# A change to a kernel

A Trainium2 kernel in raw Bass. Each change is traced through the code before it is run; then its result is given, and at the end why.

## The inputs

From the reference program:

~~~python
D_MODEL = 1024
BATCH = 1
SEQ = 512
DEPTH = 1
D_MIX = D_MODEL
CONV_CH = D_MIX // 2
CONV_GROUPS = 8
CONV_K = 3
ATT_HEADS = 8
ATT_W = D_MIX - CONV_CH
HEAD_DIM = ATT_W // ATT_HEADS
Q_BLOCK = 128
PROJ_COLS = 3 * CONV_CH + 3 * ATT_W + ATT_HEADS
PEER_HEADS = 8
N_KEYS = 128
N_EXPERTS = N_KEYS * N_KEYS
PEER_TOPK = 16
D_KEY = 256
TOKEN_CHUNK = 128
EPS = 1e-6
kernel_name = "hymba_conv_fox_peer_adaln_block"
_drawn_inputs = setup_inputs
def setup_inputs(seed: int = 0) -> dict:
    key = jax.random.key(seed)
    ks = jax.random.split(key, 17)
    nrm = jax.random.normal
    f32 = jnp.float32
    return {
        "x": nrm(ks[0], (BATCH, SEQ, D_MODEL), f32),
        "c": nrm(ks[1], (BATCH, D_MODEL), f32),
        "w_ada": nrm(ks[2], (DEPTH, D_MODEL, 6 * D_MODEL), f32) * (0.5 * D_MODEL ** -0.5),
        "b_ada": 0.01 * nrm(ks[3], (DEPTH, 6 * D_MODEL), f32),
        "norm1_g": 1.0 + 0.02 * nrm(ks[4], (DEPTH, D_MODEL), f32),
        "w_in": nrm(ks[5], (DEPTH, D_MODEL, PROJ_COLS), f32) * D_MODEL ** -0.5,
        "b_fgate": jax.random.uniform(ks[6], (DEPTH, ATT_HEADS), f32, 1.0, 4.0),
        "conv_w": nrm(ks[7], (DEPTH, CONV_K, CONV_CH), f32) * CONV_K ** -0.5,
        "q_norm_g": 1.0 + 0.02 * nrm(ks[8], (DEPTH, HEAD_DIM), f32),
        "k_norm_g": 1.0 + 0.02 * nrm(ks[9], (DEPTH, HEAD_DIM), f32),
        "w_out": nrm(ks[10], (DEPTH, D_MIX, D_MODEL), f32) * D_MIX ** -0.5,
        "norm2_g": 1.0 + 0.02 * nrm(ks[11], (DEPTH, D_MODEL), f32),
        "w_peer_q": nrm(ks[12], (DEPTH, D_MODEL, PEER_HEADS * D_KEY), f32) * D_MODEL ** -0.5,
        "sub_keys_1": nrm(ks[13], (DEPTH, N_KEYS, D_KEY // 2), f32) * (D_KEY // 2) ** -0.5,
        "sub_keys_2": nrm(ks[14], (DEPTH, N_KEYS, D_KEY // 2), f32) * (D_KEY // 2) ** -0.5,
        "expert_u": nrm(ks[15], (DEPTH, N_EXPERTS, D_MODEL), f32) * D_MODEL ** -0.5,
        "expert_v": nrm(ks[16], (DEPTH, N_EXPERTS, D_MODEL), f32) * 0.5,
    }
def setup_inputs(seed=0):
    import zlib
    import numpy as np
    out = dict(_drawn_inputs(seed))
    spreads = {}
    factors = {'b_ada': 3.659,
     'norm1_g': 4.715,
     'q_norm_g': 64.0,
     'k_norm_g': 64.0,
     'norm2_g': 39.632,
     'b_fgate': 16.799}
    for name, (base, spread) in spreads.items():
        noise = np.random.default_rng([zlib.crc32(name.encode()), seed]).standard_normal(out[name].shape)
        drawn = base * np.exp(spread * noise) if base else spread * noise
        out[name] = __import__('jax').numpy.asarray(drawn.astype(out[name].dtype))
    for name, factor in factors.items():
        out[name] = (out[name] * factor).astype(out[name].dtype)
    return out
~~~

## The kernel

This version passes the check below. Parts that the changes do not touch are left out, as marked.

~~~python
from contextlib import ExitStack
import concourse.bass as bass
from concourse import mybir
F32 = mybir.dt.float32
F32R = mybir.dt.float32r
BF16 = mybir.dt.bfloat16
U32 = mybir.dt.uint32
ALU = mybir.AluOpType
ACT = mybir.ActivationFunctionType
AX = mybir.AxisListType
P = 128
D = 1024
T = 512
DK = D // P
TT = T // P
HEADS = 8
HD = 64
CT = 4
# ... lines 19 to 22 left out
LOWEST = -3.0e38
MASKED = -1.0e30
RING = 4
LINE = 1024
AREA = 107 * 1024 + 256
C_V, C_Q, C_CONV, C_OUT, C_PEER, C_U, C_E = 0, 4, 12, 24, 32, 48, 176
ADA = 48
LATE_PARTS = (2, 4, 5, 3)
HEAD_TILES = (0, 3, 3, 2, 3, 3, 2, 3)
OUT_TILES = (2, 2, 2, 2, 2, 2, 1, 0)
# ... lines 33 to 35 left out
QW = D // QUARTERS
# ... lines 37 to 42 left out
HALF = T // 2
PAIR = TT // 2
ROWS = 8
SPLIT = D // 2
COEFS = 4
# ... lines 48 to 61 left out
DECAY_RING = 3
SM_C, SM_BADA, SM_G1, SM_G2, SM_CW, SM_GQ, SM_GK, SM_BF = 0, 8, 56, 64, 72, 84, 85, 86
SM_N = SM_BF + 1
def build(nc, x_t, small, w_fg, sub_keys, w_ada, w_front, out_t):
# ... lines 66 to 68 left out
    with ExitStack() as ctx:
        def sb(name, shape, dt):
            return ctx.enter_context(nc.sbuf_tensor(name, shape, dt))
        def sem(name):
            return ctx.enter_context(nc.semaphore(name))
        mod = sb("mod", [P, ADA], F32)
        stat = sb("stat", [P, 2, 4, TT], F32)
# ... lines 76 to 81 left out
        identb = sb("identb", [P, P], BF16)
        maskb = sb("maskb", [P, P], BF16)
# ... lines 84 to 87 left out
        ahi = sb("ahi", [P, DK, T], F32R)
        alo = sb("alo", [P, DK, T], F32R)
# ... lines 90 to 94 left out
        gqs = sb("gqs", [P, 1], F32)
# ... lines 96 to 98 left out
        def at(name, kib, shape, dt):
            n = 4 if dt != BF16 else 2
            for d in shape[1:]:
                n *= d
            assert area + kib * 1024 + n <= area + AREA, (name, area, kib, n)
            return nc.alloc_sbuf_tensor_at(name, shape, dt, offset=int(area + kib * 1024))
        ada1 = at("ada1", 0, [P, 2 * DK, D], F32)
        adasum1 = at("adasum1", 66, [P, QUARTERS, 2 * QW], F32)
        wfg = at("wfg", 60, [P, D], F32)
        wfg_hi = at("wfg_hi", 0, [P, D], F32R)
        wfg_lo = at("wfg_lo", 4, [P, D], F32R)
        fz = at("fz", 56, [HEADS, 6, T], F32)
        qsq_hi = at("qsq_hi", 8, [P, 2, T], F32R)
        qsq_lo = at("qsq_lo", 12, [P, 2, T], F32R)
        head_ones_r = at("head_ones_r", 16, [P, P], F32R)
        yhi = at("yhi", 0, [P, DK, T], F32R)
        ylo = at("ylo", 16, [P, DK, T], F32R)
        q_of = [at(f"q_of{h}", (32, 34, 36, 38, 81.25, 101.25, 103.25, 105.25)[h], [P, T], F32) for h in range(HEADS)]
        kn = at("kn", 40, [P, CT, T], F32)
        vt = at("vt", 48, [P, TT, T], F32)
        probs = [[at(f"probs{b}_{q}", 56 + 5 * b + q * (q + 1) / 4, [P, (q + 1) * P], F32) for q in range(TT)]
                 for b in range(2)]
        probs_t = [[at(f"probs_t{b}_{k}", (66 + (0, 2, 3.5, 4.5)[k], (14, 77, 30, 78.5)[k])[b], [P, T - k * P], F32)
                    for k in range(TT)] for b in range(2)]
        decay = at("decay", 71, [P, DECAY_RING, T], F32)
        zbuf = at("zbuf", 79, [P, T + 2], F32)
        neg_f = at("neg_f", 68, [HEADS, T], F32)
# ... lines 126 to 133 left out
        diag = at("diag", 62, [P, TT, P], F32)
# ... lines 135 to 144 left out
        top_v = at("top_v", 30, [P, TT, 2 * PH, TOPK], F32)
        top_i = at("top_i", 34, [P, TT, 2 * PH, TOPK], U32)
# ... lines 147 to 157 left out
        esum = at("esum", 101.5, [P, 2, TT * PH], F32)
# ... lines 159 to 181 left out
        root = sb("root", [P, 2, TT], F32)
        ps = ctx.enter_context(nc.psum_tensor("ps", [P, 8, 512], F32))
# ... lines 184 to 187 left out
        norm_sums = ps[:, 2, 0:TT]
# ... lines 189 to 203 left out
        sums = [ps[:, 4:6, :].rearrange("p b n -> p (b n)"), ps[:, 7, :]]
# ... lines 205 to 209 left out
        def dense_turned(pair):
            return ps[:, 2 * (pair % 2) + pair // 2, :]
        raw_loaded = [sem(f"raw_loaded{s}") for s in range(RING)]
        hi_ready = sem("hi_ready")
        lo_ready = sem("lo_ready")
        chunk_used = sem("chunk_used")
        small_in = sem("small_in")
        x_in = [sem(f"x_in{half}") for half in range(2)]
        wfg_in = sem("wfg_in")
        keys_in = sem("keys_in")
        consts = sem("consts")
        exp_c = sem("exp_c")
        silu_ready = sem("silu_ready")
        ada1_in = [sem(f"ada1_in{k}") for k in range(2 * DK)]
        ada1_summed = sem("ada1_summed")
        ada1_done = sem("ada1_done")
        ada2_in = [sem(f"ada2_in{k}") for k in range(ADA_RING)]
        ada2_used = sem("ada2_used")
# ... lines 228 to 245 left out
        alo_first_ready = sem("alo_first_ready")
        alo_ready = sem("alo_ready")
        wfg_hi_ready = sem("wfg_hi_ready")
        wfg_lo_ready = sem("wfg_lo_ready")
        v_taken = sem("v_taken")
        fg_done = sem("fg_done")
# ... lines 252 to 258 stand in the diff
        head_ones_ready = sem("head_ones_ready")
        qss_ready = sem("qss_ready")
        qstd_ready = sem("qstd_ready")
        qk_ready = sem("qk_ready")
        decay_stored = sem("decay_stored")
        decay_in = [sem(f"decay_in{d}") for d in range(DECAY_RING)]
        logits_done = sem("logits_done")
        logits_taken = sem("logits_taken")
        max_ready = sem("max_ready")
        exp_ready = sem("exp_ready")
        probs_ready = sem("probs_ready")
        pt_done = sem("pt_done")
# ... lines 271 to 314 left out
        turned = sem("turned")
        out_done = sem("out_done")
        dense_done = sem("dense_done")
        dense_taken = [sem(f"dense_taken{t}") for t in range(PAIR)]
        out_ready = sem("out_ready")
        stored = sem("stored")
# ... lines 321 to 327 stand in the diff
        def chunks_to_take(h):
            return [before - 1] if h == 0 else step_chunks(h - 1)
        def head_tiles(h):
            return range(sum(HEAD_TILES[:h]), sum(HEAD_TILES[:h + 1]))
        def out_tiles(j):
            first = sum(HEAD_TILES) + sum(OUT_TILES[:j])
            return range(first, first + OUT_TILES[j])
        def lo_parts(n, k):
            return (alo_first_ready, alo_ready)[n], k + 1
        def conv_bank(n):
            return (6, 5)[n] if n < before else n % 2
        def conv_taken(n):
            return ((cgate_ready, z_ready, yconv_ready)[n % 3], n // 3 + 1)
# ... lines 341 to 350 left out
        def _(sp):
            def load(c, slot, lo_before):
                if lo_before is not None:
                    sp.wait_ge(lo_ready, lo_before)
                sp.dma_start(raw[:, slot, :], w_front[c]).then_inc(raw_loaded[slot], 16)
            def load_slab(g, j, slot, lo_before):
                sp.wait_ge(lo_ready, lo_before)
                some = w_front[bass.ds(g * RING + C_U, RING), :, 2 * j * P:2 * (j + 1) * P]
                sp.dma_start(raw[:, slot, :].rearrange("p (c n) -> p c n", c=RING), some.rearrange("c p n -> p c n"))\
                  .then_inc(raw_loaded[slot], 16)
            def load_again(e, s):
                if isinstance(e, int) and e < POOL_LO + RING:
                    sp.wait_ge(lo_ready, C_E + e - RING + 1)
                else:
                    sp.wait_ge(u_lo_ready, e - (POOL_LO + RING - 1))
                sp.dma_start(raw[:, s % RING, :], w_front[C_U + e]).then_inc(raw_loaded[s % RING], 16)
            def values_load(e, s):
                if not isinstance(e, int) or e >= RING:
                    if not whole(e - RING):
                        sp.wait_ge(values_ready, halves_left(e - RING))
                    sp.wait_ge(value_lo_ready, e - (RING - 1))
                sp.dma_start(values_in[:, s % RING, :], w_front[C_E + e]).then_inc(values_loaded[s % RING], 16)
            def load_front(c):
                load(c, c % RING, c - RING + 1 if c >= RING else None)
            sp.dma_start(sm[:, :], small).then_inc(small_in, 16)
            for half in range(2):
                some = slice(half * DK // 2, (half + 1) * DK // 2)
                sp.dma_start(xt[:, some, :], x_t[:, some, :]).then_inc(x_in[half], 16)
            def ada_rows(k, part):
                return w_ada[k * P:(k + 1) * P, part * D:(part + 1) * D]
            for q in range(QUARTERS):
                for j in range(DK // 2):
                    for part in range(2):
                        first = part * D + q * QW
                        some = w_ada[2 * j * P:(2 * j + 2) * P, first:first + QW].rearrange("(k p) c -> p k c", k=2)
                        sp.dma_start(ada_pair(q, j)[:, :, part, :], some).then_inc(ada1_in[q * DK // 2 + j], 16)
                load_front(q)
            for c in range(RING, 2 * RING - 1):
                load_front(c)
            sp.wait_ge(ada1_done, QUARTERS)
            sp.dma_start(wfg[:, :], w_fg).then_inc(wfg_in, 16)
            sp.dma_start(keys[:, :, :], sub_keys).then_inc(keys_in, 16)
# ... lines 393 to 399 stand in the diff
                if c == C_Q + RING + 4:
                    sp.wait_ge(neg_f_ready, 1)
                    sp.dma_start(decay_dram, neg_f[:, :]).then_inc(decay_stored, 16)
            sp.wait_ge(decay_stored, 16)
            for h in range(DECAY_RING):
                decay_load(h)
            sp.wait_ge(qk_ready, 2 * CT)
            def ada_load(a):
                if a >= ADA_RING:
                    sp.wait_ge(ada2_used, a - ADA_RING + 1)
                sp.dma_start(ada2[:, a % ADA_RING, :], ada_rows(a % DK, LATE_PARTS[a // DK]))\
                  .then_inc(ada2_in[a % ADA_RING], 16)
            for h in range(HEADS):
                tiles = head_tiles(h)
                if 1 <= h <= HEADS - DECAY_RING:
                    decay_load(h + DECAY_RING - 1)
                for a in tiles[:ADA_RING]:
                    ada_load(a)
                for n in step_chunks(h):
                    load_front(C_CONV + n + RING)
# ... lines 420 to 429 left out
            def u_step(e, q, s, again=None):
# ... lines 431 to 434 left out
                if s == RING - 1:
                    for t in range(PAIR):
                        sp.wait_ge(gelu_done, e + 2 + t)
                        sp.dma_start(gelu_dram[t, :, q, :], gelus[t]).then_inc(gelu_stored[t], 16)
            def gate_store(b, buf):
                sp.wait_ge(scat_added, 8 * b + 10)
# ... lines 441 to 452 left out
            def gate_load(g, buf):
                sp.dma_start(gates[:, buf, :, :], gate_dram[g]).then_inc(gate_in[buf], 16)
            for e in range(U_C, NK):
                u_step(e, e // RING, e % RING, again=e - (NK - 7) if e >= NK - 7 else None)
                if e == U_C + 10:
                    for b in range(2):
                        sp.wait_ge(gate_stored[b], 16 * (BLOCKS // 2 + 1))
# ... lines 460 to 463 left out
            def v_step(e, s, chunk=True, values=True, group=None):
# ... lines 465 to 468 left out
                if group is not None:
                    sp.wait_ge(prod_ready, e + 1)
# ... lines 471 to 475 left out
            for n, j in enumerate(DENSE_ORDER):
                sp.wait_ge(out_ready, DK + n + 1)
                sp.dma_start(out_t[j * P:(j + 1) * P, :], xt[:, j, :]).then_inc(stored, 16)
            sp.wait_ge(stored, 16 * DK)
        @block.gpsimd
        def _(pool):
            g = nc.gpsimd
            g.memset(ones[:, :], 1.0).then_inc(consts, 1)
            g.memset(ident[:, :], 0.0).then_inc(consts, 1)
            g.memset(identb[:, :], 0.0).then_inc(consts, 1)
            g.memset(head_ones[:, :], 0.0).then_inc(consts, 1)
            g.memset(maskb[:, :], 0.0).then_inc(consts, 1)
            g.memset(zbuf[:, 0:2], 0.0).then_inc(consts, 1)
            g.iota(iota_key[:, :], [[1, NK]], base=0, channel_multiplier=0,
                   allow_small_or_imprecise_dtypes=True).then_inc(consts, 1)
            g.iota(iota_slot[:, :], [[1, TOPK]], base=0, channel_multiplier=0,
                   allow_small_or_imprecise_dtypes=True).then_inc(consts, 1)
            pool.wait_ge(consts, 8)
            g.affine_select(out=ident[:, :], in_=ident[:, :], compare_op=ALU.not_equal, fill=1.0, base=0,
                            pattern=[[-1, P]], channel_multiplier=1).then_inc(consts, 1)
            g.affine_select(out=identb[:, :], in_=identb[:, :], compare_op=ALU.not_equal, fill=1.0, base=0,
                            pattern=[[-1, P]], channel_multiplier=1).then_inc(consts, 1)
            g.affine_select(out=maskb[:, :], in_=maskb[:, :], compare_op=ALU.is_ge, fill=MASKED, base=0,
                            pattern=[[-1, P]], channel_multiplier=1).then_inc(consts, 1)
            for b in range(P // HD):
                part = slice(b * HD, (b + 1) * HD)
                pool.wait_ge(consts, 11 + b)
                g.memset(head_ones[part, part], 1.0).then_inc(consts, 1)
            def lo_part(c, s):
                pool.wait_ge(hi_ready, c + 1)
                g.tensor_tensor(wlo[:, s, :], raw[:, s, :], whi[:, s, :].bitcast(F32), ALU.subtract)\
                 .then_inc(lo_ready, 1)
            pool.wait_ge(consts, 13)
# ... lines 509 to 511 left out
            for i in range(PAIRS_ON_DVE, DK // 2):
                pool.wait_ge(sq_ready, 2 * i + 2)
                first, second = (squares[2 * i + n][:, :] for n in range(2))
                g.tensor_tensor(first, first, second, ALU.add).then_inc(sq_paired_pool, 1)
            for c in range(RING):
# ... lines 517 to 519 left out
                for k in range(2 * c + SCALED_FIRST, min(2 * c + SCALED_FIRST + 2, DK)):
                    g.tensor_tensor(scaled[k][:, :], xt[:, k, :], rstd[:, :], ALU.mult).then_inc(scaled_pool_ready, 1)
                for k in (2 * c, 2 * c + 1):
                    pool.wait_ge(hfull_ready, k + 1)
                    g.tensor_tensor(alo[:, k, :], hfull[:, k % 2, :], ahi[:, k, :].bitcast(F32), ALU.subtract)\
                     .then_inc(alo_first_ready, 1)
            for c in range(RING, 2 * RING):
                lo_part(c, c % RING)
# ... lines 528 to 539 stand in the diff
            def fetch_row(m):
                n, t, slot = m // PAIR, m % PAIR, m % ROWS
                if m >= ROWS:
                    pool.wait_ge(row_added, m - ROWS + 1)
                g.indirect_dma_start(rows[slot][:, :], None, w_front.rearrange("c p n -> (c p) n"),
                                     bass.IndirectOffsetOnAxis(row_at[:, t * P + n:t * P + n + 1], 0))\
# ... lines 546 to 568 left out
        def _(act):
            a = nc.scalar
            def split(c, slot, loads, used):
                act.wait_ge(raw_loaded[slot], 16 * loads)
                if used is not None:
                    act.wait_ge(chunk_used, used)
# ... lines 575 to 584 left out
            a.activation(silu[:, 0, :], sm[:, SM_C:SM_C + DK], ACT.Exp, scale=-1.0).then_inc(exp_c, 1)
            def square(out, k):
                a.activation(out, xt[:, k, :], ACT.Square).then_inc(sq_ready, 1)
            def norm_root(n, out, sums):
                act.wait_ge(ss_ready, n + 1)
                a.activation(out, sums, ACT.Sqrt, bias=eps[:, :], scale=1.0 / D).then_inc(std_ready, 1)
            def modulated_hi(k, part):
                act.wait_ge(hraw_ready, k + 1)
                a.activation(ahi[:, k, :], hraw2[:, k % 2, :], ACT.Identity, bias=sh(part, k)).then_inc(ahi_ready, 1)
            def first_hi(k):
# ... lines 595 to 599 left out
                scale, shift = gs[:, 0, k:k + 1], sh(0, k)
                a.activation(ahi[:, k, :], scaled[k][:, :], ACT.Identity, bias=shift, scale=scale).then_inc(ahi_ready, 1)
                if k >= 2:
                    act.wait_ge(alo_first_ready, k - 1)
                a.activation(hfull[:, k % 2, :], scaled[k][:, :], ACT.Identity, bias=shift, scale=scale).then_inc(hfull_ready, 1)
# ... lines 605 to 617 left out
            act.wait_ge(consts, 13)
# ... lines 619 to 621 left out
            act.wait_ge(chunk_used, C_Q)
# ... lines 623 to 625 left out
            a.activation(fz[:, 3, :], fz[:, 2, :], ACT.Exp).then_inc(fg_ln, 1)
            act.wait_ge(fg_ln, 1)
            a.activation(fz[:, 4, :], fz[:, 3, :], ACT.Ln, bias=1.0).then_inc(fg_ln, 1)
            def head_root(i):
# ... lines 630 to 632 left out
                a.activation(std[:, i % 2, :], ps[:, 3 + i % 2, :], ACT.Sqrt, bias=eps[:, :], scale=1.0 / HD)\
                 .then_inc(qstd_ready, 1)
            for i in range(2 * CT):
                split_front(C_Q + i + 3)
                act.wait_ge(chunk_used, C_Q + i + 1)
                if i >= 2:
                    act.wait_ge(qsq_lo_ready, i - 1)
                a.activation(sq[:, i % 2, :], ps[:, QK_BANKS[i % 4], :], ACT.Square).then_inc(qsq_ready, 1)
# ... lines 641 to 646 left out
            def conv_part(n):
                act.wait_ge(chunk_used, C_CONV + n + 1)
                i = n // 3
                if n % 3 == 0:
                    if i >= 1:
                        act.wait_ge(z_ready, i)
                    a.activation(cgate[:, :], ps[:, conv_bank(n), :], ACT.Copy).then_inc(cgate_ready, 1)
                elif n % 3 == 2:
                    act.wait_ge(yconv_ready, i + 1)
                    a.activation(yhi[:, i, :], yconv[:, :], ACT.Copy).then_inc(yconv_hi, 1)
            split_front(C_CONV + 3)
            head_root(2 * CT - 1)
            act.wait_ge(qk_ready, 2 * CT)
            conv_part(0)
            split_front(C_CONV + 4)
            for h in range(HEADS + 1):
                if h < HEADS:
# ... lines 664 to 683 stand in the diff
                if h >= 2 and h % 2 == 0:
                    act.wait_ge(pv_done, h // 2)
                    a.activation(yhi[:, CT + h // 2 - 1, :], ps[:, 6, :], ACT.Copy).then_inc(att_hi, 1)
            for j in range(DK):
                split_front(C_OUT + j + 3)
                act.wait_ge(x_updated, j + 1)
# ... lines 690 to 700 left out
            for c in range(2 * PH):
                split_front(C_PEER + c + 3)
                act.wait_ge(chunk_used, C_PEER + c + 1)
# ... lines 704 to 713 left out
            def group_gelu(e, q):
# ... lines 715 to 717 left out
                act.wait_ge(chunk_used, e + (C_U + 1))
# ... lines 719 to 723 left out
            def weights_exp(pair):
                act.wait_ge(topk_done, pair + 1)
                some = slice(pair * HALF, (pair + 1) * HALF)
                a.activation(picked[:, 2, some], picked[:, 2, some], ACT.Exp).then_inc(gate_exp, 1)
# ... lines 728 to 748 left out
            def again_split(e, q, s):
                act.wait_ge(raw_loaded[s], 16 * (q + (C_E // RING + 1)))
                if isinstance(e, int) and e < PAIRED:
                    act.wait_ge(chunk_used, C_E + e - RING + 1)
                else:
                    act.wait_ge(chunk_used, e + (C_E - PAIRED + 1))
# ... lines 755 to 766 left out
            def v_step(e, q, s, chunk=True, take=True):
                act.wait_ge(chunk_used, e + (C_E + 1))
# ... lines 769 to 796 left out
        def _(dve):
# ... lines 798 to 806 left out
            v.tensor_tensor(silu[:, 0, :], sm[:, SM_C:SM_C + DK], silu[:, 2, :], ALU.mult).then_inc(silu_ready, 1)
            def add_square(k):
# ... lines 809 to 811 left out
                else:
                    dve.drain()
                    v.tensor_tensor(sqsum[:, :] if k == DK - 2 else squares_so_far, squares_so_far, sq2[:, k % 2, :],
                                    ALU.add).then_inc(sq_added, 1)
            def token_reciprocals():
# ... lines 817 to 819 left out
                for t in range(TT):
                    v.tensor_scalar(diag[:, t, :], ident[:, :], root[:, 1, t:t + 1], None, ALU.mult).then_inc(diag_ready, 1)
            def make_hraw(k):
# ... lines 823 to 826 left out
                v.scalar_tensor_tensor(hraw2[:, k % 2, :], xt[:, k, :], gs[:, 1, k:k + 1],
                                       rstds[1],
                                       ALU.mult, ALU.mult).then_inc(hraw_ready, 1)
            def make_alo(k, part):
                dve.wait_ge(ahi_ready, DK + k + 1)
                v.scalar_tensor_tensor(alo[:, k, :], hraw2[:, k % 2, :], sh(part, k),
                                       ahi[:, k, :].bitcast(F32),
                                       ALU.add, ALU.subtract).then_inc(alo_ready, 1)
# ... lines 835 to 840 left out
            def ada_term(total, k, tile, ready, so_far):
                if k == 0:
                    v.tensor_scalar(total, tile, silu[:, 0, 0:1], None, ALU.mult).then_inc(ready, 1)
                else:
                    v.scalar_tensor_tensor(total, tile, silu[:, 0, k:k + 1], so_far, ALU.mult, ALU.add).then_inc(ready, 1)
            def take_mod(n, done, bank=7):
                first = LATE_PARTS[n] * DK
                dve.wait_ge(adasum_done, done)
                v.tensor_tensor(mod[:, first:first + DK], ps[:, bank, first:first + DK],
                                sm[:, SM_BADA + first:SM_BADA + first + DK], ALU.add).then_inc(mod_ready, 1)
            def pair_squares(i):
                dve.wait_ge(sq_ready, 2 * i + 2)
                first, second = (squares[2 * i + n][:, :] for n in range(2))
                v.tensor_tensor(first, first, second, ALU.add).then_inc(sq_paired, 1)
# ... lines 855 to 866 left out
            def first_mod(q):
# ... lines 868 to 870 left out
                v.tensor_tensor(columns(mod[:, 0:2 * DK]), columns(ps[:, 7, 0:2 * DK]),
                                columns(sm[:, SM_BADA:SM_BADA + 2 * DK]), ALU.add).then_inc(mod_ready, 1)
                dve.drain()
                k0 = 2 * q
                v.scalar_tensor_tensor(gs[:, 0, k0:k0 + 2], mod[:, DK + k0:DK + k0 + 2], 1.0,
                                       sm[:, SM_G1 + k0:SM_G1 + k0 + 2], ALU.add, ALU.mult).then_inc(gs_ready, 1)
# ... lines 877 to 883 left out
            for k in range(SCALED_FIRST):
                v.tensor_tensor(scaled[k][:, :], xt[:, k, :], rstds[0], ALU.mult).then_inc(scaled_ready, 1)
# ... lines 886 to 892 left out
            v.tensor_scalar(fz[:, 0, :], ps[0:HEADS, 5, :], sm[0:HEADS, SM_BF:SM_BF + 1], None, ALU.add)
            dve.drain()
            v.tensor_scalar(fz[:, 1, :], fz[:, 0, :], -1.0, None, ALU.mult)
# ... lines 896 to 902 left out
            v.tensor_tensor_scan(neg_f[:, :], fz[:, 1, :], fz[:, 0, :], 0.0, ALU.mult, ALU.add)\
# ... lines 904 to 910 left out
            def head_normed(i):
                dve.drain()
                dve.wait_ge(qstd_ready, i + 1)
                v.reciprocal(rstd[:, :], std[:, i % 2, :])
                dve.drain()
                if i >= CT:
                    v.scalar_tensor_tensor(kn[:, i % CT, :], ps[:, QK_BANKS[i % 4], :], sm[:, SM_GK:SM_GK + 1], rstd[:, :],
                                           ALU.mult, ALU.mult).then_inc(qk_ready, 1)
                    return
                for b in range(2):
                    own = slice(b * HD, (b + 1) * HD)
                    last = v.scalar_tensor_tensor(q_of[2 * i + b][own, :], ps[own, QK_BANKS[i % 4], :], gqs[own, :],
                                                  rstd[own, :], ALU.mult, ALU.mult)
                last.then_inc(qk_ready, 1)
            for i in range(2 * CT):
                head_squares_lo(i)
                if i >= 1:
                    head_normed(i - 1)
            head_normed(2 * CT - 1)
            def conv_part(n):
                i = n // 3
                if n % 3 == 1:
                    dve.wait_ge(cgate_ready, i + 1)
                    dve.wait_ge(chunk_used, C_CONV + n + 1)
                    v.tensor_tensor(zbuf[:, 2:T + 2], ps[:, conv_bank(n), :], cgate[:, :], ALU.mult).then_inc(z_ready, 1)
                    dve.drain()
                    w = [sm[:, SM_CW + 3 * i + k:SM_CW + 3 * i + k + 1] for k in range(3)]
                    v.tensor_scalar(taps[:, :], zbuf[:, 0:T], w[0], None, ALU.mult)
                    for k in (1, 2):
                        dve.drain()
                        v.scalar_tensor_tensor(taps[:, :], zbuf[:, k:T + k], w[k], taps[:, :], ALU.mult, ALU.add)
                    dve.drain()
                elif n % 3 == 2:
                    dve.wait_ge(chunk_used, C_CONV + n + 1)
                    v.tensor_tensor(yconv[:, :], ps[:, conv_bank(n), :], taps[:, :], ALU.mult).then_inc(yconv_ready, 1)
# ... lines 946 to 958 left out
                    ada_term(adasum3[:, :] if a == ADA_LATE - 1 else total, a % DK, ada2[:, a % ADA_RING, :], ada2_used, total)
            def heads_lo(pair):
                k = CT + pair
                dve.wait_ge(att_hi, pair + 1)
                v.tensor_tensor(ylo[:, k, :], ps[:, 6, :], yhi[:, k, :].bitcast(F32), ALU.subtract)\
# ... lines 964 to 981 stand in the diff
                    conv_part(n)
                if h < HEADS:
                    dve.wait_ge(exp_ready, 4 * h + 4)
                    v.reciprocal(stat[:, b, 3, :], stat[:, b, 2, :])
                    dve.drain()
                    for q in range(TT):
                        last = v.tensor_scalar(probs[b][q][:, :], probs[b][q][:, :], stat[:, b, 3, q:q + 1], None,
                                               ALU.mult)
                    last.then_inc(probs_ready, 1)
                for n in chunks_to_take(h):
                    conv_lo(n)
                if h < HEADS:
                    ada_late(head_tiles(h))
            heads_lo(CT - 1)
# ... lines 996 to 998 left out
            v.scalar_tensor_tensor(gs[:, 1, :], mod[:, 4 * DK:5 * DK], 1.0, sm[:, SM_G2:SM_G2 + DK],
                                   ALU.add, ALU.mult)
            for j in range(DK):
                if j >= 1:
                    add_square(j - 1)
                dve.wait_ge(chunk_used, C_OUT + j + 1)
                v.scalar_tensor_tensor(xt[:, j, :], ps[:, j % 2, :], sh(2, j), xt[:, j, :], ALU.mult, ALU.add)\
# ... lines 1006 to 1011 left out
            def rank_scores(c):
                dve.wait_ge(scores_taken, c + 1)
                tiles = [scores[:, c % SCORE_RING, t * NK:(t + 1) * NK] for t in range(TT)]
                rest = [scores_b[:, t * NK:(t + 1) * NK] for t in range(TT)]
                for t in range(TT):
                    v.max(top_v[:, t, c, 0:8], tiles[t])
                dve.drain()
                for t in range(TT):
                    v.match_replace(rest[t], top_v[:, t, c, 0:8], tiles[t], LOWEST)
# ... lines 1021 to 1075 left out
            def weights_normed(pair):
                dve.wait_ge(gate_exp, pair + 1)
# ... lines 1078 to 1102 left out
            def make_onehots(g, s):
# ... lines 1104 to 1106 left out
                first, second, hi, lo = (tok[:, m, tokens].unsqueeze(2).to_broadcast(wide) for m in range(4))
# ... lines 1108 to 1113 left out
                v.tensor_tensor(o[:, :, 2 * NK:3 * NK], same, lo, ALU.mult).then_inc(onehot_ready, 1)
# ... lines 1115 to 1143 left out
            for t in range(PAIR):
                some = slice(t * P, (t + 1) * P)
# ... lines 1146 to 1149 left out
            def make_prod(e):
# ... lines 1151 to 1156 left out
                v.tensor_tensor(prod[:, e % PAIRED, :].rearrange("p (b t) -> p b t", t=TOK_BLOCK),
                                gelu_of(e).rearrange("p (b t) -> p b t", t=TOK_BLOCK),
                                gates[:, g % 2, :, s * TOK_BLOCK:(s + 1) * TOK_BLOCK], ALU.mult).then_inc(prod_ready, 1)
# ... lines 1160 to 1163 left out
            def scale_coefs(b):
                dve.wait_ge(coef_in[b % COEF_RING], 16 * PAIR * COEFS * (b // COEF_RING + 1))
                some = slice(b * COEFS, (b + 1) * COEFS)
# ... lines 1167 to 1211 left out
            def add_out(j, f):
# ... lines 1213 to 1215 left out
                v.scalar_tensor_tensor(x_j, total, sh(5, j), x_j, ALU.mult, ALU.add).then_inc(out_ready, 1)
# ... lines 1217 to 1228 left out
        def _(pe):
            mm = nc.tensor.matmul
            pe.sem_inc(scat_done, 4)
            def column(k):
                return slice(k * P, (k + 1) * P)
# ... lines 1234 to 1239 left out
            def weights(slot, k):
                return whi[:, slot, column(k)], wlo[:, slot, column(k)]
            def project(c, out, hi, lo):
                pe.wait_ge(lo_ready, c + 1)
                product(out, [(weights(c % RING, k), (hi[:, k, :], lo[:, k, :])) for k in range(DK)])\
                    .then_inc(chunk_used, 1)
            def project_as_ready(chunks, outs, hi, lo, waits):
                for n, (k, hi_wait, lo_wait) in enumerate(waits):
                    def lo_product(c, out):
                        last = mm(out, weights(c % RING, k)[0], lo[:, k, :], start=False, stop=n == DK - 1)
                        if n == DK - 1:
                            last.then_inc(chunk_used, 1)
                    pe.wait_ge(*(lo_wait if n else hi_wait))
                    for c, out in zip(chunks, outs):
                        if n == 0:
                            pe.wait_ge(lo_ready, c + 1)
                        wh, wl = weights(c % RING, k)
# ... lines 1257 to 1290 left out
            pe.wait_ge(consts, 13)
# ... lines 1292 to 1300 left out
            def value_products(k, acts, weight, final=False):
                c, half = C_V + k // 2, k % 2
                for t in range(TT):
                    last = mm(ps[:, t, :], acts[:, k, column(t)], weight[:, c % RING, half * T:(half + 1) * T],
                              start=k == 0 and acts is ahi and weight is whi, stop=final)
                return last
            for c in range(C_V, C_Q):
                first, second = 2 * (c - C_V), 2 * (c - C_V) + 1
                pe.wait_ge(hi_ready, c + 1)
                pe.wait_ge(ahi_ready, first + 1)
                value_products(first, ahi, whi)
                pe.wait_ge(lo_ready, c + 1)
                value_products(first, ahi, wlo)
                pe.wait_ge(ahi_ready, second + 1)
                value_products(second, ahi, whi)
                if c < C_Q - 1:
                    first_modulation(c - C_V + 1)
                value_products(second, ahi, wlo)
                pe.wait_ge(*lo_parts(0, first))
                value_products(first, alo, whi)
                pe.wait_ge(*lo_parts(0, second))
                value_products(second, alo, whi, final=second == DK - 1).then_inc(chunk_used, 1)
            pe.wait_ge(wfg_lo_ready, 1)
            product(ps[:, 5, :], [((wfg_hi[:, column(k)], wfg_lo[:, column(k)]), (ahi[:, k, :], alo[:, k, :]))
                                  for k in range(DK)]).then_inc(fg_done, 1)
            def head_squares(i):
                pe.wait_ge(qsq_lo_ready, i + 1)
                out = ps[:, 3 + i % 2, :]
                mm(out, head_ones_r[:, :], qsq_hi[:, i % 2, :], start=True, stop=False)
                mm(out, head_ones_r[:, :], qsq_lo[:, i % 2, :], start=False, stop=True).then_inc(qss_ready, 1)
            for i in range(2 * CT):
                if i < 3:
                    pe.wait_ge(v_taken, i + 1)
                elif i >= 4:
                    pe.wait_ge(qk_ready, i - 3)
                project(C_Q + i, ps[:, QK_BANKS[i % 4], :], ahi, alo)
                if i == 1:
                    pe.wait_ge(v_taken, TT)
# ... lines 1339 to 1351 stand in the diff
                    pe.wait_ge(pt_taken, 4 * h + k - 1)
                for q in range(k, TT):
                    last = nc.tensor.transpose(ps[:, 4 + k % 2, column(q)], probs[h % 2][q][:, column(k)], ident[:, :])
                last.then_inc(pt_done, 1)
            def weighted_values(pair):
                if pair >= 1:
                    pe.wait_ge(att_lo, pair)
                pe.wait_ge(pt_taken, 8 * pair + 8)
                for k in range(TT):
                    for b in range(2):
                        h = 2 * pair + b
# ... lines 1363 to 1394 stand in the diff
                    for n in step_chunks(h)[1:]:
                        conv_chunk(n)
            project_as_ready([C_OUT], [ps[:, 0, :]], yhi, ylo,
                             [(CT + k, (att_hi, k + 1), (att_lo, k + 1)) for k in range(CT - 1)]
                             + [(k, (yconv_hi, k + 1), (yconv_lo, k + 1)) for k in range(CT)]
                             + [(DK - 1, (att_hi, CT), (att_lo, CT))])
            for j in range(1, DK):
                if j >= 2:
                    pe.wait_ge(x_updated, j - 1)
                project(C_OUT + j, ps[:, j % 2, :], yhi, ylo)
            def token_sums(tile, first=False, final=False):
                for t in range(TT):
                    last = mm(norm_sums[:, t:t + 1], tile[:, column(t)], ones[:, 0:1], start=first and t == 0, stop=final,
# ... lines 1408 to 1412 left out
            token_sums(sqsum, first=True)
            pe.wait_ge(sq_ready, 2 * DK)
            token_sums(sq2[:, (DK - 1) % 2, :], final=True).then_inc(ss_ready, 1)
            for t in range(TT):
                pe.wait_ge(diag_ready, t + 1)
                last = mm(rstds[1][:, column(t)], ones[:, :], diag[:, t, :], start=True, stop=True)
            last.then_inc(rstd_ready, 1)
            late_modulation(2, bank=6)
            def key_scores(c):
# ... lines 1422 to 1424 left out
                for t in range(TT):
                    last = mm(ps[:, 2 + c % 2, column(t)], pq[:, c % 2, column(t)], keys[:, c % 2, :],
# ... lines 1427 to 1429 left out
            project_as_ready([C_PEER, C_PEER + 1], [ps[:, 0, :], ps[:, 1, :]], ahi, alo,
# ... lines 1431 to 1438 left out
            def u_slab(e, s):
                pe.wait_ge(lo_ready, e + (C_U + 1))
                wh, wl = (w[:, s % RING, :].rearrange("p (c k n) -> p c k n", c=RING, k=2) for w in (whi, wlo))
# ... lines 1442 to 1453 left out
                last.then_inc(chunk_used, 1)
# ... lines 1455 to 1484 left out
            def split_products(e, half, final):
                slot = e % PAIRED
                some = slice(half * SPLIT, (half + 1) * SPLIT)
# ... lines 1488 to 1511 left out
            def again(e, s):
# ... lines 1513 to 1518 left out
                else:
                    pe.wait_ge(lo_ready, e + (C_E + 1))
                product(u_again, [(weights(s % PAIRED, k), (ahi[:, k, 0:HALF], alo[:, k, 0:HALF])) for k in range(DK)])\
                    .then_inc(chunk_used, 1)
# ... lines 1523 to 1531 left out
            def turn(pair):
# ... lines 1533 to 1592 left out
~~~

## The check

Each version is built for the chip and then run in the instruction-level simulator with its race detector on. The run must end, and the outputs must be finite and agree with the reference within bounds. A version can fail by a data race, a semaphore race, a deadlock, NaN or inf, wrong values, a read of memory that it has not written, or a refusal by the build. The simulator fills memory that was never written with NaN and refuses most reads of bytes that still belong to an earlier tile.

## Change 1, to the kernel above

~~~diff
--- before.py
+++ after.py
@@ -252,7 +252,6 @@
         fg_neg = sem("fg_neg")
         fg_ln = sem("fg_ln")
         neg_f_ready = sem("neg_f_ready")
-        zeros_ready = sem("zeros_ready")
         qsq_ready = sem("qsq_ready")
         qsq_hi_ready = sem("qsq_hi_ready")
         qsq_lo_ready = sem("qsq_lo_ready")
@@ -321,7 +320,7 @@
         QK_BANKS = (0, 1, 2, 7)
         def sh(part, k):
             return mod[:, part * DK + k:part * DK + k + 1]
-        before, twice = 2, (2, 5)
+        before, twice = 2, (2, 4)
         def step_chunks(h):
             first = before + h + sum(h > k for k in twice)
             return [first] + ([first + 1] if h in twice else [])
@@ -393,7 +392,7 @@
             def decay_load(h):
                 d = h % DECAY_RING
                 if h >= DECAY_RING:
-                    sp.wait_ge(logits_taken, 4 * (h - DECAY_RING + 1))
+                    sp.wait_ge(logits_taken, 8 * ((h - DECAY_RING) // 2 + 1))
                 sp.dma_start(decay[:, d, :], decay_dram[h:h + 1, :].to_broadcast([P, T])).then_inc(decay_in[d], 16)
             for c in range(2 * RING - 1, C_CONV + before + RING):
                 load_front(c)
@@ -528,12 +527,6 @@
             pool.wait_ge(ada1_done, QUARTERS)
             pool.wait_ge(hfull_ready, DK)
             pool.wait_ge(lo_ready, 2 * RING)
-            for h in range(HEADS):
-                other = slice((1 - h % 2) * HD, (2 - h % 2) * HD)
-                if h >= 1:
-                    pool.wait_ge(zeros_ready, h)
-                g.memset(q_of[h][other, :], 0.0).then_inc(zeros_ready, 1)
-            pool.wait_ge(zeros_ready, HEADS)
             with pool.Fori(2, C_E // RING) as i:
                 for s in range(RING):
                     lo_part(i * RING + s, s)
@@ -664,20 +657,25 @@
                     split_front(C_CONV + step_chunks(h)[0] + 3)
                 if h == 1:
                     act.wait_ge(decay_stored, 16)
+                if h % 2 == 1:
+                    for n in chunks_to_take(h):
+                        conv_part(n)
                 if h >= 1:
                     for k in range(TT):
                         act.wait_ge(pt_done, 4 * (h - 1) + k + 1)
                         if h >= 3:
                             act.wait_ge(pv_done, (h - 1) // 2)
                         a.activation(probs_t[(h - 1) % 2][k][:, :], ps[:, 4 + k % 2, k * P:T], ACT.Copy).then_inc(pt_taken, 1)
-                if h < HEADS:
-                    act.wait_ge(max_ready, h + 1)
-                    for q in range(TT):
-                        pr = probs[h % 2][q]
-                        a.activation(pr[:, :], pr[:, :], ACT.Exp, bias=stat[:, h % 2, 1, q:q + 1],
-                                     accum_out=stat[:, h % 2, 2, q:q + 1]).then_inc(exp_ready, 1)
-                for n in chunks_to_take(h):
-                    conv_part(n)
+                if h < HEADS and h % 2 == 0:
+                    act.wait_ge(max_ready, h // 2 + 1)
+                    for b in range(2):
+                        for q in range(TT):
+                            pr = probs[b][q]
+                            a.activation(pr[:, :], pr[:, :], ACT.Exp, bias=stat[:, b, 1, q:q + 1],
+                                         accum_out=stat[:, b, 2, q:q + 1]).then_inc(exp_ready, 1)
+                if h % 2 == 0:
+                    for n in chunks_to_take(h):
+                        conv_part(n)
                 if h < HEADS:
                     for n in step_chunks(h)[1:]:
                         split_front(C_CONV + n + 3)
@@ -964,18 +962,23 @@
                  .then_inc(att_lo, 1)
             for h in range(HEADS + 1):
                 b = h % 2
-                if h < HEADS:
-                    dve.wait_ge(decay_in[h % DECAY_RING], 16 * (h // DECAY_RING + 1))
+                if h < HEADS and b == 0:
+                    for own in (h, h + 1):
+                        dve.wait_ge(decay_in[own % DECAY_RING], 16 * (own // DECAY_RING + 1))
                     if h >= 2:
                         dve.wait_ge(pt_done, 4 * (h - 1))
                     for q in range(TT):
                         n = (q + 1) * P
-                        dve.wait_ge(logits_done, 4 * h + q + 1)
-                        v.tensor_tensor_reduce(out=probs[b][q][:, :], in0=ps[:, 2 + q % 2, 0:n], in1=decay[:, h % DECAY_RING, 0:n],
-                                               scale=1.0, scalar=LOWEST, op0=ALU.add, op1=ALU.max,
-                                               accum_out=stat[:, b, 0, q:q + 1]).then_inc(logits_taken, 1)
+                        if h >= 2:
+                            dve.wait_ge(pt_done, 4 * (h - 1) + q + 1)
+                        for m in range(2):
+                            dve.wait_ge(logits_done, 4 * h + 2 * q + m + 1)
+                            v.tensor_tensor_reduce(out=probs[m][q][:, :], in0=ps[:, 2 + m, 0:n],
+                                                   in1=decay[:, (h + m) % DECAY_RING, 0:n],
+                                                   scale=1.0, scalar=LOWEST, op0=ALU.add, op1=ALU.max,
+                                                   accum_out=stat[:, m, 0, q:q + 1]).then_inc(logits_taken, 1)
                     dve.drain()
-                    v.tensor_scalar(stat[:, b, 1, :], stat[:, b, 0, :], -1.0, None, ALU.mult).then_inc(max_ready, 1)
+                    v.tensor_scalar(stat[:, :, 1, :], stat[:, :, 0, :], -1.0, None, ALU.mult).then_inc(max_ready, 1)
                 if h >= 3 and h % 2 == 1:
                     heads_lo(h // 2 - 1)
                 for n in chunks_to_take(h):
@@ -1339,13 +1342,20 @@
                     pe.wait_ge(head_ones_ready, 1)
                 if i >= 1:
                     head_squares(i - 1)
-            def logits(h, q):
+            def logits(pair, q):
                 n = (q + 1) * P
-                if 4 * h + q >= 2:
-                    pe.wait_ge(logits_taken, 4 * h + q - 1)
-                mm(ps[:, 2 + q % 2, 0:n], q_of[h][:, column(q)], kn[:, h // 2, 0:n], start=True, stop=False)
-                mm(ps[:, 2 + q % 2, column(q)], identb[:, :], maskb[:, :], start=False, stop=True)\
-                    .then_inc(logits_done, 1)
+                if 8 * pair + 2 * q >= 2:
+                    pe.wait_ge(logits_taken, 8 * pair + 2 * q)
+                own = [slice(b * HD, (b + 1) * HD) for b in range(2)]
+                for b in range(2):
+                    mm(ps[:, 2 + b, 0:n], q_of[2 * pair + b][own[b], column(q)], kn[own[b], pair, 0:n],
+                       start=True, stop=False)
+                for turn in range(2):
+                    for b in range(2):
+                        some = own[(b + turn) % 2]
+                        last = mm(ps[:, 2 + b, column(q)], identb[some, :], maskb[some, :], start=False, stop=turn == 1)
+                        if turn == 1:
+                            last.then_inc(logits_done, 1)
             def probs_transposed(h, k):
                 pe.wait_ge(probs_ready, h + 1)
                 if 4 * h + k >= 2:
@@ -1363,32 +1373,53 @@
                         last = mm(ps[b * HD:(b + 1) * HD, 6, k * P:T], vt[:, k, h * HD:(h + 1) * HD], probs_t[b][k][:, :],
                                   start=k == 0, stop=k == TT - 1)
                 last.then_inc(pv_done, 1)
+            def conv_piece(n, i):
+                c, out = C_CONV + n, ps[:, conv_bank(n), :]
+                if i == 0:
+                    if n >= before + 2:
+                        pe.wait_ge(*conv_taken(n - 2))
+                    pe.wait_ge(lo_ready, c + 1)
+                for k in (2 * i, 2 * i + 1):
+                    wh, wl = weights(c % RING, k)
+                    mm(out, wh, ahi[:, k, :], start=k == 0, stop=False)
+                    mm(out, wh, alo[:, k, :], start=False, stop=False)
+                    last = mm(out, wl, ahi[:, k, :], start=False, stop=k == DK - 1)
+                if i == TT - 1:
+                    last.then_inc(chunk_used, 1)
             def conv_chunk(n):
-                if n >= before + 2:
-                    pe.wait_ge(*conv_taken(n - 2))
-                project(C_CONV + n, ps[:, conv_bank(n), :], ahi, alo)
+                for i in range(TT):
+                    conv_piece(n, i)
             pe.wait_ge(neg_f_ready, 1)
             conv_chunk(0)
             head_squares(2 * CT - 1)
             pe.wait_ge(qk_ready, 2 * CT - 1)
             conv_chunk(1)
-            pe.wait_ge(zeros_ready, HEADS)
             pe.wait_ge(qk_ready, 2 * CT)
             for h in range(HEADS + 1):
-                for pair in range(2):
-                    if h < HEADS:
-                        logits(h, 2 * pair)
-                        logits(h, 2 * pair + 1)
-                    if h == 1 and pair == 0:
-                        for n in range(before):
-                            pe.wait_ge(*conv_taken(n))
-                    if h >= 1:
-                        probs_transposed(h - 1, 2 * pair)
-                        probs_transposed(h - 1, 2 * pair + 1)
+                if h == 1:
+                    for n in range(before):
+                        pe.wait_ge(*conv_taken(n))
+                first = step_chunks(h)[0]
+                if h % 2 == 1:
+                    for i in range(TT - 1):
+                        conv_piece(first, i)
+                    probs_transposed(h - 1, 0)
+                    probs_transposed(h - 1, 1)
+                    conv_piece(first, TT - 1)
+                    probs_transposed(h - 1, 2)
+                    probs_transposed(h - 1, 3)
+                else:
+                    if h >= 2:
+                        probs_transposed(h - 1, 0)
+                        probs_transposed(h - 1, 1)
+                    for q in range(TT):
+                        if h < HEADS:
+                            logits(h // 2, q)
+                            conv_piece(first, q)
+                        if h >= 2 and q < 2:
+                            probs_transposed(h - 1, 2 + q)
                 if h in (4, 7):
                     late_modulation((h - 4) // 3)
-                if h < HEADS:
-                    conv_chunk(step_chunks(h)[0])
                 if h >= 2 and h % 2 == 0:
                     weighted_values(h // 2 - 1)
                 if h < HEADS:
~~~

### Trace

1. Hunks in order:
- Semaphore `zeros_ready` is removed.
- `twice` goes from (2, 5) to (2, 4), which changes `step_chunks` and `chunks_to_take`.
- The `decay_load` wait becomes a multiple of 8.
- Pool's memsets of the unused `q_of` halves are removed, with their waits.
- ACT: Exp runs for two heads on even h, and `conv_part` comes first on odd h.
- DVE: the logits of two heads are reduced together, from banks 2 and 3, into `probs[0]` and `probs[1]`, with one `max_ready` per pair.
- PE `logits(pair, q)`: K=64 halves, banks 2+b, mask in two half products.
- PE: `conv_piece` replaces `conv_chunk` as a quarter chunk, and the loop is rearranged.

2. Chunks. `step_chunks`: h=0 [2], 1 [3], 2 [4,5], 3 [6], 4 [7,8], 5 [9], 6 [10], 7 [11]. All ten chunks 2..11 appear once. `chunks_to_take`: 0 [1], 1 [2], 2 [3], 3 [4,5], 4 [6], 5 [7,8], 6 [9], 7 [10], 8 [11]. At h=8 `first` is 12, but `conv_piece(first, q)` is guarded by `h < HEADS`.

3. Zeros. Does anything still read the halves that Pool used to clear? The only printed reader is `q_of[2 * pair + b][own[b], column(q)]`. `head_normed` writes exactly `q_of[2 * i + b][own, :]`, and `kn[own[b], pair, 0:n]` has the same partitions. PE waits `qk_ready` 8. No wait on `zeros_ready` remains.

4. Mask algebra. `identb[some, :]` with `maskb[some, :]` contributes the mask to output rows in `some` and 0 elsewhere. For b=0, turns 0 and 1 use halves 0 and 1; for b=1, halves 1 and 0. Each bank gets the whole mask once. `start=True` opens bank 2+b over 0:n, and the later products accumulate. The last is turn 1, where `logits_done` rises once per b: 2 per q, 8 per pair. DVE waits `4*h + 2*q + m + 1`: for h=2, q=1, m=0 that is 11, and PE has 8+2+1 = 11 there.

5. Row tiles. Operands start at partition 0 or 64 with K=64, both legal. The Trainium skill's PSUM page warns that two row tiles must not write one bank together. Order: logits r0→bank 2, r1→bank 3; turn 0 r0→2, r1→3; turn 1 r1→2, r0→3. Can turn 1's r1→2 meet turn 0's r0→2? Between them stands r1→3, of 128 columns, on the same row tile. The TensorE page says MATMULs start and end in program order. The r0→2 product therefore ends no later than r1→3, and r1→2 has to stream through the rows that r1→3 is using. The same holds for r0→3: it starts after r1→2, which follows r1→3 on its rows. No two neighbours share a bank across row tiles. That spacing keeps them apart by timing rather than by a semaphore, so some risk stays.

6. PE against DVE on banks 2 and 3. `logits(pair, q)` waits `logits_taken` at `8*pair + 2*q`: pair 0, q=1 gives 2; pair 1, q=0 gives 8; pair 3, q=3 gives 30. That is every earlier reduction, so both banks are free. While DVE reads bank 2 after its increment, PE writes other banks, such as bank 3 or the conv bank 0/1. Bank 3's earlier squares are finished by `qk_ready` 8.

7. Decay ring. Loads 3..7 wait 8, 8, 16, 16, 24. Slot 0's head 0 and slot 1's head 1 belong to pair 0 (8); slot 2's head 2 and slot 0's head 3 to pair 1 (16); slot 1's head 4 to pair 2 (24). DVE at h=4 needs heads 4 and 5, issued by SP at h=2 and 3; the latter needs 16, reached in DVE h=2. At h=6 it needs head 7, issued at SP h=5 after 24, reached in DVE h=4. `decay_in` values 16*(own//3+1) match.

8. `probs` reuse. DVE at h=2 writes `probs[0]` after `pt_done` 4. `probs[1][q]` is last read by transposition k=q of head 1, and DVE waits 4+q+1. Is there a cycle with the interleaved transposes? PE h=2 issues transposes k=0,1, then logits q=0, piece, k=2, logits q=1, piece, k=3, logits q=2. `logits(1,2)` needs `logits_taken` 12, which needs `pt_done` 6, already issued. DVE q=2 and 3 need 7 and 8, both issued before `logits(1,2)`. Transpose k=2 needs `pt_taken` 5 from ACT h=2, which precedes ACT's wait on `max_ready`.

9. `probs[1]` is now written at h=0, over 61..66 KiB, where `fz` (56..68) lay. DVE's scan consumes `fz` earlier in its own program, and the left-out lines between cannot be followed. PE starts logits only after `neg_f_ready`, and DVE's reduction needs `logits_done`, so the write stands behind it. `wfg` at 60 feeds `wfg_lo`, used before `fg_done`.

10. `stat`. The negation over `stat[:, :, 1, :]` follows a drain. ACT's reads of it for pair 0 end by `exp_ready` 8, awaited at DVE h=1, before the rewrite at h=2. ACT rewrites `stat[..2..]` after `max_ready` 2, past both reciprocals. `exp_ready` 4h+4: h=0 needs 4, h=1 needs 8, and ACT h=0 supplies 8.

11. Conv banks. `conv_piece(n,0)` waits `conv_taken(n-2)`: n=4 `yconv_ready` 1 (DVE h=1); n=5 `cgate_ready` 2 (ACT h=2, after Exp; PE issued all pair 1 logits earlier); n=6 `z_ready` 2 (DVE h=3); n=7 `yconv_ready` 2 (DVE h=3); n=8 `cgate_ready` 3 (ACT h=4; PE is past the logits); n=9 `z_ready` 3; n=10 `yconv_ready` 3; n=11 `cgate_ready` 4 (ACT h=6). Each lies earlier or is independent of what follows. Chunks 0 and 1 in banks 6 and 5 are awaited at h=1, before the first transpose uses bank 5.

12. Is ACT's odd-step order a cycle? At h=3 it runs chunks 4 and 5 before taking head 2. DVE h=3 needs `att_hi` 1 (ACT h=2), `cgate_ready` 2 and `chunk_used` 18, all from h=2. At h=1 chunk 2 needs `chunk_used` 15, from PE h=0. At h=8 chunk 11 follows the takes of head 7, and DVE h=8 has no logits.

13. Loads and splits. SP h=1 brings chunk 19, split by ACT at h=2; SP h=2 brings 20, 21; h=4 brings 23, 24. ACT splits 23 at the end of h=4, and 24 at h=5. Ring slots are released by one `chunk_used` at `i == TT - 1`, after the last weight read. `late_modulation` at h=4 and 7 has 8 and 16 tiles behind it (sums of `HEAD_TILES`).

14. Transposes. At h odd four are issued for head h-1; at even h≥2, two and then two; at h=8 `q < 2` gives the last pair. `pt_done` totals 32, and `weighted_values(3)` follows with `pt_taken` 32.

15. No fault follows from the printed lines. The riskiest new access is the half-mask product from the other row tile into bank 2+b, closed by the alternating `own[(b + turn) % 2]` with in-order matmuls; the early write of `probs[1]` is closed by `pt_done` at `4 * (h - 1) + q + 1`. The forecast is a pass, with the remaining doubt on how row tiles sharing a bank are judged.

Verdict before the run: it passes the check (chance of passing: 80 in 100).

### Result

The version failed with a data race.

~~~text
PsumBankConflict: PSUM bank conflict (core 0): PE WRITE(ps) and the earlier PE WRITE(ps) both use PSUM bank 2, partitions 0-31, and nothing orders them: the earlier instruction is PE instruction #428 and engine PE is only synchronized with PE instructions through #401. PSUM collision: two Tensor Engine matmuls from different row tiles (stationary operands at SBUF partitions 0 and 64, tiling mode 64x128) write the same PSUM bank quadrant (partitions 0-127 and 0-127) without ordering. The PE array runs different row tiles of one tiling mode concurrently; on trn2 this is NRT error 1004 (PSUM_COLLISION) at 4 or more fp32 columns per matmul and silently wrong sums at 1-2 columns.
Prior Instruction I-10225 :  PE Matmult out=[dt.float32@ps_set+1024:[[4096, 128], [1, 128]]] in=[dt.bfloat16@maskb_set:[[128, 64], [1, 128]], dt.bfloat16@identb_set:[[128, 64], [1, 128]]] start_tensor_calc=False stop_tensor_calc=False tile_size=(64, 128) tile_position=(0, 0) 
Current Instruction I-10227 :  PE Matmult out=[dt.float32@ps_set+1024:[[4096, 128], [1, 128]]] in=[dt.bfloat16@maskb_set+8192:[[128, 64], [1, 128]], dt.bfloat16@identb_set+8192:[[128, 64], [1, 128]]] start_tensor_calc=False stop_tensor_calc=True tile_size=(64, 128) tile_position=(64, 0)  update:S[logits_done]++1
~~~

## Trying a fix

The message names two PE writes to bank 2. The prior one, I-10225, multiplies partitions 0-63 of `identb` and `maskb` at tile_position (0, 0); the current one, I-10227, uses the halves at partition 64 and tile_position (64, 0). They are the b=0 products of turns 0 and 1 in `logits`. Only the bank 3 product of turn 0 lies between, and no wait. The change's `own[(b + turn) % 2]` sends two row tiles into one bank, and queue order does not order such writes. Bank 3 has the same slip with the halves exchanged. A repair can supply completion of turn 0 before turn 1. One increment on turn 0's last product covers both banks, because matmuls complete in order; this keeps the K=64 logits. Between values of q, `logits_taken` already orders the banks.

~~~diff
--- before.py
+++ after.py
@@ -253,4 +253,5 @@
         fg_ln = sem("fg_ln")
         neg_f_ready = sem("neg_f_ready")
+        mask_half = sem("mask_half")
         qsq_ready = sem("qsq_ready")
         qsq_hi_ready = sem("qsq_hi_ready")
@@ -1352,4 +1353,6 @@
                        start=True, stop=False)
                 for turn in range(2):
+                    if turn == 1:
+                        pe.wait_ge(mask_half, 4 * pair + q + 1)
                     for b in range(2):
                         some = own[(b + turn) % 2]
@@ -1357,4 +1360,6 @@
                         if turn == 1:
                             last.then_inc(logits_done, 1)
+                    if turn == 0:
+                        last.then_inc(mask_half, 1)
             def probs_transposed(h, k):
                 pe.wait_ge(probs_ready, h + 1)
~~~

Each call of `logits` raises `mask_half` once, so the counts run from 1 to 16 and match `4 * pair + q + 1`. Turn 1 then starts after every earlier write of banks 2 and 3, the K=64 logits included. The wait asks only for products already issued, so it cannot deadlock. The semaphore takes the place of `zeros_ready` in number. The remaining doubt is a second fault in the rearranged heads or in left-out lines. Chance of passing: 84 in 100.

The patched version passed the check.

The run confirms that waiting for `mask_half` between the two turns removes the reported conflict, and that no other fault stops the check; the patched version was not run on a chip. The patch cures the fault in both banks. It gives up the overlap between the two turns. Turn 1's bank 2 product also waits for turn 0's bank 3 product, slightly more than that bank needs. The K=64 logits and the half masks stay.

## Why change 1 failed

The rule comes from the message and from the Trainium skill's PSUM page. Different row tiles may not write one bank at the same time, and software must synchronise them.

Before the change, `q_of[h][:, column(q)]` and `identb[:, :], maskb[:, :]` gave products over all 128 rows, so the logits banks had no row tiles to keep apart.

The skill's page measured error 1004 at four or more columns for such writes, and these have 128, so the pattern can be harmful on a chip. This exact spacing, with one product between, was not run there.

The trace in hindsight. Step 5 went wrong. It found the right sequence and quoted the right warning, then closed it with "The r0→2 product therefore ends no later than r1→3, and r1→2 has to stream through the rows that r1→3 is using."

It took the spacing on the input rows for an ordering of the writes. The TensorE page says that row tiles run concurrently and that the drain of one matmul overlaps the fill of the next. Freed input rows are therefore no proof that an earlier product has finished writing. The failing version has no wait inside its two mask loops; the patched version puts one before turn 1.

Step 15 repeated the error by naming "the alternating `own[(b + turn) % 2]`" as what closes the risk. The index only chooses the order of the halves. Here each bank takes both half masks from `identb[some, :]` and `maskb[some, :]`, so in either order of these halves it is written from both row tiles and needs a wait or an explicit drain. The recounted numbers of steps 2, 6, 7, 11 and 13 hold.

To carry over. When a matmul is split over the contraction rows, list for each PSUM bank and 32-partition quadrant the start partition of every operand whose product is written there. In one tiling mode, writes from two different row tiles to the same quadrant of one bank need a wait for completion or an explicit drain between them. The wait may be direct, as with `mask_half`, or pass through another engine, as with `logits_taken`. Program order on the PE queue does not count as a wait.
